# A change to a kernel

A Trainium2 kernel in raw Bass. Each change is traced through the code before it is run; then its result is given, and at the end why.

## The inputs

From the reference program:

~~~python
D_MODEL = 1024
BATCH = 1
SEQ = 256
DEPTH = 1
DEC_BATCH = 8
DEC_SEQ = 4
PAST_LEN = 2048
PAGE_SIZE = 128
N_META = 16
D_HG = D_MODEL // 2
HG_HEADS = 4
HG_DK = D_HG // HG_HEADS
HG_DV = D_HG // HG_HEADS
HG_CHUNK = 16
D_SSM = D_MODEL - D_HG
SSM_GROUP = 16
SSM_GROUPS = D_SSM // SSM_GROUP
SSM_STATE = 64
D_IN = 4 * D_HG + D_SSM
PEER_HEADS = 8
PEER_NKEYS = 128
PEER_EXPERTS = PEER_NKEYS * PEER_NKEYS
PEER_TOPK = 16
PEER_DHALF = 128
PEER_BLOCK = 256
DN_ALPHA = (2.0 * DEPTH) ** 0.25
DN_BETA = (8.0 * DEPTH) ** -0.25
LN_EPS = 1e-5
RMS_EPS = 1e-6
kernel_name = 'hymba_hgrn2_s5_peer_step'
F32 = jnp.float32
~~~

The reference program's inputs, by name, type and shape:

~~~text
x_prompt: float32 [1, 256, 1024]
x_sample: float32 [8, 4, 1024]
state_hgrn: float32 [1, 8, 4, 128, 128]
state_ssm_re: float32 [1, 8, 32, 64]
state_ssm_im: float32 [1, 8, 32, 64]
meta_tokens: float32 [16, 1024]
ln_emb_g: float32 [1024]
ln_emb_b: float32 [1024]
lb_logits: float32 [2, 512]
w_in: float32 [1, 1024, 2560]
b_in: float32 [1, 2560]
hg_norm_g: float32 [1, 512]
ssm_a_re: float32 [1, 32, 64]
ssm_a_im: float32 [1, 32, 64]
ssm_log_dt: float32 [1, 32]
ssm_b_re: float32 [1, 32, 64, 16]
ssm_b_im: float32 [1, 32, 64, 16]
ssm_c_re: float32 [1, 32, 16, 64]
ssm_c_im: float32 [1, 32, 16, 64]
ssm_d: float32 [1, 512]
w_glu: float32 [1, 512, 512]
b_glu: float32 [1, 512]
w_out: float32 [1, 1024, 1024]
ln1_g: float32 [1, 1024]
ln1_b: float32 [1, 1024]
peer_w_q: float32 [1, 1024, 2048]
peer_keys: float32 [1, 8, 2, 128, 128]
peer_u: float32 [1, 16384, 1024]
peer_v: float32 [1, 16384, 1024]
ln2_g: float32 [1, 1024]
ln2_b: float32 [1, 1024]
~~~

## The kernel

This version passes the check below. Parts that the changes do not touch are left out, as marked.

~~~python
from contextlib import ExitStack
import concourse.bass as bass
from concourse import mybir
from concourse.alu_op_type import AluOpType as ALU
ACT = mybir.ActivationFunctionType
F32 = mybir.dt.float32
F32R = mybir.dt.float32r
U8 = mybir.dt.uint8
U32 = mybir.dt.uint32
AX = mybir.AxisListType.X
P = 128
D = 1024
DC = D // P
META, SEQ, NB, NS = 16, 256, 8, 4
NPROMPT = META + SEQ
NSAMP = NB * NS
NT = NPROMPT + NSAMP
TILES = [(0, 128), (128, 128), (256, 48)]
T2P = 16
T2_ROWS = 48
HEADS = 4
DHG = 512
NPAIR = 16
SC = 4
NCH = NT // SC
NCP = NPROMPT // SC
PH = 8
NK = 128
TOPK = 16
NP = NT - META
PTILES = [(0, 128), (128, 128), (256, 32)]
ND = SEQ
NG = 32
QB = 2 * PH
U_ROUND = QB // 4
V_ROUND = U_ROUND + NK // 4
ROUNDS = V_ROUND + NK // 4
V_HALF = 8 * V_ROUND
EXP_ROUND = U_ROUND + 12
G_FIRST = 56
GROUPS = ND // 4
G_ROUND = U_ROUND + G_FIRST // 4
SUM_AT = 104
TAIL = NK - 4
V_ROWS = (QB + NK) * NK
ALPHA = 2.0 ** 0.25
LN_EPS = 1e-5
RMS_EPS = 1e-6
LOWEST = -3.4028234663852886e38
PI_IN = 3.1415925
TWO_PI_HI = 6.28125
TWO_PI_MID = 0.0019350051879882812
TWO_PI_LO = 3.019916050561733e-07
ROUND = 12582912.0
COLS = {}
# ... lines 56 to 58 left out
NCOLS = sum(n for _, n in COLS.values())
def trunk(nc, x_prompt, x_sample, meta, state, cols_in, s5bc, rows_in, masks_in, consts_in,
# ... lines 61 to 63 left out
    with ctx:
        ARENA = 16512
        def at(name, first, shape, dt=F32):
            return nc.alloc_sbuf_tensor_at(name, shape, dt, offset=ARENA + 4 * first)
        def sem(name):
            return ctx.enter_context(nc.semaphore(name))
        bank = [ctx.enter_context(nc.psum_tensor(f"bank{i}", [P, 512], F32)) for i in range(8)]
# ... lines 71 to 107 left out
        iota = at("iota", 40064, [P, P])
# ... lines 109 to 125 left out
        cm_scan = at("cm_scan", 24160, [P, 2, NPAIR, NCP])
        gate_sig = [at(f"gate_sig{t}", first, [P, DHG]) for t, first in enumerate((35552, 36064, 45208))]
        store = at("store", 0, [P, NK, ND])
        xw = at("xw", 40192, [P, 2, DC, NP], F32R)
        raw = at("raw", 44800, [P, 4, D])
        parts = at("parts", 48896, [P, 4, 2, D // 2], F32R)
        scores_s = at("scores_s", 28256, [P, 4, NK])
        idx_f = at("idx_f", 28768, [P, 2, 3, P])
        assert G_FIRST * ND <= 24160
        tk_sc = at("tk_sc", 29536, [P, 2 * PH + 2, TOPK])
        tk_sum = at("tk_sum", 29824, [P, 2 * PH + 2])
        tk_val = at("tk_val", 29856, [P, 4, TOPK])
        tk_idx = at("tk_idx", 29920, [P, 4, TOPK], U32)
        tk_idxf = at("tk_idxf", 29984, [P, 4, TOPK])
        tk_ci = at("tk_ci", 30048, [P, 2, TOPK], U32)
        tk_ab = at("tk_ab", 30080, [P, 2, 2, TOPK], U32)
        tk_abf = at("tk_abf", 30144, [P, 2, 2, TOPK])
        tk_cand = at("tk_cand", 30208, [P, 2, TOPK, TOPK])
        tk_eq = at("tk_eq", 30720, [P, 2, 2, TOPK, TOPK])
        key_s = at("key_s", 31744, [P, 2, NG])
        row_f = at("row_f", 31808, [P, 2, NG])
        sel_s = at("sel_s", 32768, [P, NG])
        row_u = at("row_u", 32800, [P, 2, NG], U32)
        g_s = at("gate_s", 32864, [P, NG])
        a_s = at("a_s", 32896, [P, NG])
        c_s = at("c_s", 32928, [P, NG])
        idx_t = at("idx_t", 32960, [P, 3, ND])
        hot1 = at("hot1", 33728, [P, 2, 4, P])
        hot_g = at("hot_g", 34752, [P, 2, 4, P])
        w_hi = at("w_hi", 33728, [P, 2, ND], F32R)
        w_lo = at("w_lo", 34752, [P, 2, ND], F32R)
        x_s = at("x_samples", 35840, [P, D])
        u_got = [at(f"u_got{k}", 36864 + 1024 * k, [P, D]) for k in range(3)]
        v_got = [at(f"v_got{k}", 36864 + 1024 * k, [P, D]) for k in range(3)] + [at("v_got3", 43264, [P, D])]
        x_res = at("x_res", 40192, [P, 2, D])
        acc_s = at("acc_s", 42240, [P, D])
        iota_ps = bank[4][:, 384:512]
        rows_ln2 = at("rows_ln2", 0, [P, 2, D])
        tail_parts = at("tail_parts", 4096, [P, 4, 2, D // 2], F32R)
        tail_w = at("tail_w", 8192, [P, 2, 2, ND], F32R)
        def v_parts(b, half, a):
            if TAIL <= b < TAIL + 2:
                return tail_parts[:, 2 * (b - TAIL) + half, a, :]
            return parts[:, 2 * (b % 2) + half, a, :]
        def v_weights(b, a):
            if TAIL <= b < TAIL + 2:
                return tail_w[:, b - TAIL, a, :]
            return (w_hi, w_lo)[a][:, b % 2, :]
        taken = [0]
        def vec(n):
            taken[0] += n
            assert taken[0] <= 440
            return small[:, taken[0] - n:taken[0]]
        def col(name):
            a, n = COLS[name]
            return cols[:, a:a + n]
        s5v = [vec(16) for _ in range(22)]
        stats = vec(36)
# ... lines 184 to 187 left out
        JOBS = [("xT", t, i) for t in range(3) for i in range(2)]
# ... lines 189 to 192 left out
        LEVELS = [0, 1, 2, 4, 8, 16, 32, 64]
        def level_tiles(h):
            return [0, 1, 2] if h <= 8 else [0, 1]
        def tiles_before(h):
            return sum(len(level_tiles(k)) for k in LEVELS if 0 < k < h)
        BETWEEN = {h: job for h, job in zip(LEVELS, [("gate", t) for t in range(2)] + [("y", b) for b in range(3)])}
# ... lines 199 to 209 left out
        MIX_ORDER = [2, 0, 1]
# ... lines 211 to 221 left out
        J = {name: n for n, name in enumerate(JOBS)}
# ... lines 223 to 225 left out
        def bank_of(*name):
            return bank[J[name] % 8]
        def computed(eng, *name):
            if name[0] == "Q":
                eng.wait_ge(parts_used, 4 + 2 * (name[1] + 1))
            else:
                eng.wait_ge(ps_full, sum(other[0] != "Q" for other in JOBS[:J[name] + 1]))
        def readout(ins, *name):
            ins.then_inc(ps_read[J[name] % 8], 1)
        def evacuated(eng, *name):
            eng.wait_ge(ps_read[J[name] % 8], J[name] // 8 + 1)
        def x1_parts(t, i, a):
            t0, n = TILES[t]
            m = max(META - t0, 0)
            return (bank_of("x1T", t, i)[:, 0:4 * n].rearrange("p (c n) -> p c n", n=n)[:, :, m:n],
                    xw[:, a, 4 * i:4 * i + 4, t0 + m - META:t0 + n - META])
# ... lines 242 to 286 left out
        ms_ready = sem("ms_ready")
        rms_ready = sem("rms_ready")
        og_ready = sem("og_ready")
        glu_s = sem("glu_s")
        x1_ready = sem("x1_ready")
        xw_ready = sem("xw_ready")
        tk_neg = sem("tk_neg")
        tk_exp = sem("tk_exp")
        idx_ready = sem("idx_ready")
        hi_ready = sem("hi_ready")
        lo_ready = sem("lo_ready")
        parts_used = sem("parts_used")
        gelu_done = sem("gelu_done")
        idxT_full = sem("idxT_full")
        idxT_ready = sem("idxT_ready")
        hots_ready = sem("hots_ready")
        hot_used = sem("hot_used")
        applied = sem("applied")
        copied = sem("copied")
        gelu_bank = sem("gelu_bank")
        u_read = sem("u_read")
        whi_ready = sem("whi_ready")
        wlo_ready = sem("wlo_ready")
        res_back = sem("res_back")
        res_moved = sem("res_moved")
        sel_ready = sem("sel_ready")
        rows_known = sem("rows_known")
        u_row = [sem(f"u_row{k}") for k in range(3)]
        v_row = [sem(f"v_row{k}") for k in range(4)]
        dotted = sem("dotted")
        act_s = sem("act_s")
        c_ready = sem("c_ready")
        v_added = sem("v_added")
        ys_full = sem("ys_full")
        yj_read = sem("yj_read")
        rows2_sem = sem("rows2_sem")
        centred = sem("centred")
        scaled = sem("scaled")
        y_out_ready = sem("y_out_ready")
        y_last_ready = sem("y_last_ready")
        y_sample_ready = sem("y_sample_ready")
        y_full = sem("y_full")
        def chain(eng, s):
            count = [0]
            def link(ins):
                count[0] += 1
                ins.then_inc(s, 1)
                eng.wait_ge(s, count[0])
            return link
        def cmul(eng, link, out, x, a, tmp):
            eng.tensor_tensor(tmp[0], x[0], a[0], ALU.mult)
            eng.tensor_tensor(tmp[1], x[1], a[1], ALU.mult)
            eng.tensor_tensor(tmp[2], x[0], a[1], ALU.mult)
            link(eng.tensor_tensor(tmp[3], x[1], a[0], ALU.mult))
            eng.tensor_tensor(out[0], tmp[0], tmp[1], ALU.subtract)
            link(eng.tensor_tensor(out[1], tmp[2], tmp[3], ALU.add))
        def cmul_conj(eng, link, out, x, a, tmp):
            eng.tensor_tensor(tmp[0], x[0], a[0], ALU.mult)
            eng.tensor_tensor(tmp[1], x[1], a[1], ALU.mult)
            eng.tensor_tensor(tmp[2], x[1], a[0], ALU.mult)
            link(eng.tensor_tensor(tmp[3], x[0], a[1], ALU.mult))
            eng.tensor_tensor(out[0], tmp[0], tmp[1], ALU.add)
            link(eng.tensor_tensor(out[1], tmp[2], tmp[3], ALU.subtract))
        def wide(v, n):
            return v.unsqueeze(2).broadcast_to([P, NPAIR, n])
        masks = mask_words[:, :].bitcast(U8)
        def mask(h, t):
            k = [0, 1, 2, 4, 8, 16].index(h)
            if t < 2:
                m, w, n = masks[:, k * 128:(k + 1) * 128], 128, 128
            else:
                m, w, n = masks[:48, 768 + k * 48:768 + (k + 1) * 48], 48, 48
            return m.unsqueeze(1).broadcast_to([n, HEADS, w])
        w_groups = [(w_in, 2048), (w_in, 512), (w_in, 0), (w_in, 1024), (w_in, 1536),
                    (w_out, 0), (w_out, 512)]
        W_LAST = [("u", 3), ("f", 3), ("q", 3), ("gate", 2), ("gate", 1)]
        W_GROUP = {"u": 0, "f": 1, "q": 2, "v": 3, "gate": 4}
# ... lines 364 to 366 left out
        def side(x, h, t, which):
            t0, n = TILES[t]
            v = x[:, :, t0:t0 + n]
            return v if h == 1 else v.rearrange("p h (b s k) -> p h b s k", s=2, k=h)[:, :, :, which, :]
        def later(x, h, t):
            return side(x, h, t, 1)
        def earlier(x, h, t):
            return side(x, h, t, 0)
# ... lines 375 to 390 left out
        def _(sp):
# ... lines 392 to 396 left out
            def load_w(n):
                if n >= 2:
                    computed(sp, *W_LAST[n - 2])
                w, c0 = w_groups[n]
                sp.dma_start(w_ring[:, n % 2, :, :],
                             w[:, c0:c0 + 512].rearrange("(c p) e -> p c e", p=P)).then_inc(w_loaded[n % 2], 16)
# ... lines 403 to 460 left out
            for g in range(4):
                sp.dma_start(x_s[NG * g:NG * g + NG, :], x_tok[T2P:48, 2, :]).then_inc(res_moved, 16)
            def load_blocks(i, slots=range(4)):
                for s in slots:
                    sp.wait_ge(lo_ready, 8 * i + 2 * (s + 1))
                    sp.dma_start(raw[:, (s + 2) % 4, :], blocks[bass.ds(4 * i + (s + 4), 1)].squeeze(0)
                                 ).then_inc(uv_landed[s], 16)
# ... lines 468 to 478 left out
            sp.wait_ge(y_sample_ready, 1)
            sp.dma_start(y_sample, x_s[0:NG, :]).then_inc(out_sem, 16)
            sp.wait_ge(y_out_ready, 1)
            sp.dma_start(y_prompt[0:P, :], x_res[:, 0, :]).then_inc(out_sem, 16)
# ... lines 483 to 488 left out
        def _(pe):
            def begin(*name):
                n = J[name]
                if n >= 8:
                    pe.wait_ge(ps_read[n % 8], n // 8)
                return bank[n % 8]
            mm = nc.tensor.matmul
            def transposes(name, srcs):
                b = begin(*name)
                for k, (src, n) in enumerate(srcs):
                    last = nc.tensor.transpose(b[:, k * n:(k + 1) * n], src, ident[:n, :n])
                last.then_inc(ps_full, 1)
            def x_transposes(kind, t, halves=(0, 1)):
                t0, n = TILES[t]
                for i in halves:
                    transposes((kind, t, i), [(x_tok[:n, t, (4 * i + c) * P:(4 * i + c + 1) * P], n)
                                              for c in range(4)])
# ... lines 506 to 509 left out
            def weights(n):
                pe.wait_ge(w_loaded[n % 2], 16 * (n // 2 + 1))
                return w_ring[:, n % 2, :, :]
            def project(kind):
                w = weights(W_GROUP[kind])
                for m in range(4):
                    b = begin(kind, m)
                    for c in range(DC):
                        last = mm(b[:, 0:NT], w[:, c, m * P:(m + 1) * P], x_t[:, c, :],
                                  start=c == 0, stop=c == DC - 1)
                    last.then_inc(ps_full, 1)
            def project_tok(kind, t):
                w = weights(W_GROUP[kind])
                t0, n = TILES[t]
                b = begin(kind, t)
                for c in range(DC):
                    last = mm(b[:n, :], x_t[:, c, t0:t0 + n], w[:, c, :], start=c == 0, stop=c == DC - 1)
                last.then_inc(ps_full, 1)
            def pair_products(names, srcs, ws):
                b = [begin(*name) for name in names]
                for c, src in enumerate(srcs):
                    for k in range(2):
                        last = mm(b[k][64 * k:64 * k + T2_ROWS, :], src, ws[k][:, c, :], start=c == 0,
                                  stop=c == DC - 1, tile_position=(0, 64 * k))
                        if c == DC - 1:
                            last.then_inc(ps_full, 1)
# ... lines 536 to 588 left out
            def chunk_outputs(b3):
                for i in range(4):
                    evacuated(pe, "toep", i)
                pe.wait_ge(hin_ready, 1)
                b = begin("y", b3)
                for k, pair in enumerate(range(6 * b3, min(6 * b3 + 6, NPAIR))):
                    o = b[:, k * NCH:(k + 1) * NCH]
                    mm(o, toep[:, pair, :], u4[:, pair, :], start=True, stop=False)
                    for r in range(2):
                        last = mm(o, cpf[:, r, pair, 32:160], h_in[:, r, pair, 0:NCH], start=False, stop=r == 1)
                last.then_inc(ps_full, 1)
# ... lines 600 to 613 left out
            def state_products(t):
                n = TILES[t][1]
                if t == 2:
                    pe.wait_ge(vm_ready, 9)
                evacuated(pe, "kend", t)
                b = begin("S", t)
                for hd in range(HEADS):
                    vv = v_mask[:, 0, hd * P:(hd + 1) * P] if t == 2 else v_tok[:n, t, hd * P:(hd + 1) * P]
                    last = mm(b[:, hd * P:(hd + 1) * P], k_end[:n, t, hd, :], vv, start=True, stop=True)
                last.then_inc(ps_full, 1)
# ... lines 624 to 644 left out
            def sample_outputs(c, g):
                for k in range(2):
                    hd = 2 * k + c
                    o = b[64 * k:64 * k + n, c * P:(c + 1) * P]
                    if g < 0:
                        last = mm(o, att[:n, 2, hd, 0:n], v_tok[:n, 2, hd * P:(hd + 1) * P], start=True,
                                  stop=False, tile_position=(0, 64 * k))
                    else:
                        st = s_samp[:, g - 1, hd, :] if g else s_prompt[:, hd, :]
                        last = mm(o, q_mask[:, g, hd, :], st, start=False, stop=g == 0, tile_position=(0, 64 * k))
                return last
# ... lines 656 to 663 left out
            def sample_state(n):
                j, hd = n // HEADS, n % HEADS
                b = begin("Sb", n)
                mm(b[:, :], k_end[:48, 2, hd, :], v_mask[:, 1 + 4 * j:5 + 4 * j, hd * P:(hd + 1) * P],
                   start=True, stop=True).then_inc(ps_full, 1)
            pe.wait_ge(z_moved, 16 * 16)
            pe.wait_ge(wglu_sem, 16)
# ... lines 671 to 703 left out
            for i in range(2):
                pe.wait_ge(x1_ready, 3 + i)
                x_transposes("x1T", MIX_ORDER[-1], (i,))
            def block_product(b, half, low, cols=NP, second=None):
                for c in range(DC):
                    if c == 4 and second:
                        second()
                    if c % 4 == 0:
                        pe.wait_ge(lo_ready, low(c // 4))
                    w = parts[:, (half + c // 4) % 4, :, (c % 4) * P:(c % 4 + 1) * P]
                    for (a, x) in ((0, 0), (0, 1), (1, 0)):
                        last = mm(b[:, 0:cols], w[:, a, :], xw[:, x, c, 0:cols],
                                  start=(c == 0 and (a, x) == (0, 0)), stop=(c == DC - 1 and a == 1))
                    if c % 4 == 3:
                        last.then_inc(parts_used, 1)
            def inputs_split(i):
                for t in range(3):
                    evacuated(pe, "x1T", t, i)
# ... lines 722 to 740 left out
            def bank_free(k):
                n = max(j for j in range(len(JOBS)) if j % 8 == k)
                pe.wait_ge(ps_read[k], n // 8 + 1)
            def u_block(i, s):
                pe.wait_ge(u_read, 4 * i + (s + 1))
                block_product(bank[(s + 2) % 4], 2 * s, lambda h: 8 * i + (2 * s + h + 1), ND)
            assert J["sc", 3, 2] % 8 == 1
            bank_free(2)
# ... lines 749 to 758 left out
            for s in range(2):
                u_block(G_ROUND - 1, s)
            for t, (t0, n) in enumerate(PTILES[:2]):
                pe.wait_ge(idx_ready, t + 1)
                for a in range(3):
                    last = nc.tensor.transpose(bank[4 + t][:, a * n:(a + 1) * n], idx_f[:n, t, a, :], ident[:n, :n])
                last.then_inc(idxT_full, 1)
            for s in range(2, 4):
                u_block(G_ROUND - 1, s)
            pe.sem_inc(applied, 2)
            pe.sem_inc(copied, 2)
            with pe.Fori(0, GROUPS // 4, 1) as i:
                for s in range(4):
                    turn = s % 2
                    pe.wait_ge(hots_ready, 4 * i + (s + 1))
                    pe.wait_ge(applied, 4 * i + (s + 1))
                    pe.wait_ge(copied, 4 * i + (s + 1))
                    for u in range(4):
                        last = mm(bank[6 + turn][:, u * P:(u + 1) * P], hot1[:, turn, u, :], hot_g[:, turn, u, :],
                                  start=True, stop=True)
                    last.then_inc(hot_used, 1)
                    u_block(i + G_ROUND, s)
            for b in range(G_FIRST + GROUPS, NK):
                u_block(U_ROUND + b // 4, b % 4)
            pe.wait_ge(applied, GROUPS + 2)
            pe.wait_ge(copied, GROUPS + 2)
            def v_block(i, s, first=False):
                pe.wait_ge(wlo_ready, 2 * i + (s + 1))
                for half in range(2):
                    pe.wait_ge(lo_ready, 4 * i + (V_HALF + 2 * s + half + 1))
                    for t in range(2):
                        for k, (w, a) in enumerate(((w_hi, 0), (w_hi, 1), (w_lo, 0))):
                            last = mm(bank[4 + 2 * t + half][:, :], w[:, s, t * P:(t + 1) * P],
                                      parts[:, 2 * s + half, a, :], start=first and k == 0, stop=False,
                                      skip_group_check=True)
                    last.then_inc(parts_used, 1)
            v_block(0, 0, first=True)
            v_block(0, 1)
            with pe.Fori(1, SUM_AT // 2, 1) as i:
# ... lines 798 to 800 left out
            for half in range(2):
                last = mm(bank[0][NG * half:NG * half + NG, :], sel_s[:, :], acc_s[:, half * 512:(half + 1) * 512],
                          start=True, stop=True, tile_position=(0, NG * half))
            last.then_inc(ys_full, 1)
            with pe.Fori(SUM_AT // 2, TAIL // 2, 1) as i:
                for s in range(2):
                    v_block(i, s)
            def tail_products(t, b, half):
                pe.wait_ge(wlo_ready, b + 1)
                pe.wait_ge(lo_ready, V_HALF + 2 * b + half + 1)
                for (w, a) in ((0, 0), (0, 1), (1, 0)):
                    last = mm(bank[4 + 2 * t + half][:, :], v_weights(b, w)[:, t * P:(t + 1) * P], v_parts(b, half, a),
                              start=False, stop=False, skip_group_check=True)
                if b == NK - 1:
                    last.then_inc(y_full, 1)
# ... lines 816 to 822 left out
        def _(act):
            act.dma_start(ident[:, :], consts_in[:, 0:P]).then_inc(consts_sem, 16)
            act.dma_start(lane[:, :], consts_in[:, 2 * P:2 * P + 9 + 2 * DC]).then_inc(consts_sem, 16)
            act.dma_start(iota[:, :], consts_in[:, P:2 * P]).then_inc(consts_sem, 16)
            link = chain(act, ach)
            A = nc.scalar.activation
            def deviation(k, t, n=None, turn=None):
                n = n or TILES[t][1]
                act.wait_ge(ln_var, 3 * k + (t if turn is None else turn) + 1)
                A(rstd[:n, 3 + t:4 + t], rstd[:n, t:t + 1], ACT.Sqrt).then_inc(ln_std, 1)
            def high_part(i, q):
                s = q // 2
                if q % 2 == 0:
                    act.wait_ge(uv_landed[s % 4], 16 * i + 16 * (s // 4 + 1))
                act.wait_ge(parts_used, 8 * i + (q + 1))
                A(parts[:, q % 4, 0, :], raw[:, (s + 2) % 4, (q % 2) * 512:(q % 2 + 1) * 512], ACT.Copy
                  ).then_inc(hi_ready, 1)
# ... lines 840 to 905 left out
            def read_output(t):
                n = TILES[t][1]
                computed(act, "o", t)
                if t == 2:
                    for k in range(2):
                        last = A(o_tok[:n, t, 256 * k:256 * k + 256], bank_of("o", t)[64 * k:64 * k + n, 0:256], ACT.Copy)
                else:
                    last = A(o_tok[:n, t, :], bank_of("o", t)[:n, :], ACT.Copy)
                readout(last, "o", t)
# ... lines 915 to 953 left out
            def read_scores(g):
                for t in range(2):
                    computed(act, "sc", g, t)
                    readout(A(scores[:, t, 4 * g:4 * g + 4, :],
                              bank_of("sc", g, t)[:, :].rearrange("p (m k) -> p m k", k=NK), ACT.Copy), "sc", g, t)
                r = slice(NG * g, NG * g + NG)
                computed(act, "sc", g, 2)
                readout(A(scores_s[r, :, :], bank_of("sc", g, 2)[r, :].rearrange("p (m k) -> p m k", k=NK),
                          ACT.Copy), "sc", g, 2)
# ... lines 963 to 970 left out
            def u_blocks(i, slots=range(4)):
                for s in slots:
                    high_part(i, 2 * s + 4)
                    high_part(i, 2 * s + 5)
                    act.wait_ge(parts_used, 8 * i + (2 * s + 6))
                    A(store[:, bass.ds(4 * i + (s - QB), 1), :].squeeze(1), bank[(s + 2) % 4][:, 0:ND],
                      ACT.Gelu_apprx_tanh).then_inc(u_read, 1)
# ... lines 978 to 988 left out
            def gelu_in_bank(b, n):
                i, s = U_ROUND + b // 4, b % 4
                mine = bank[(s + 2) % 4]
                high_part(i, 2 * s + 4)
                high_part(i, 2 * s + 5)
                act.wait_ge(parts_used, 8 * i + (2 * s + 6))
                if n < ND:
                    A(store[:, b, n:ND], mine[:, n:ND], ACT.Gelu_apprx_tanh).then_inc(gelu_done, 1)
                A(mine[:, 0:n], mine[:, 0:n], ACT.Gelu_apprx_tanh).then_inc(gelu_bank, 1)
            for g in range(GROUPS):
# ... lines 999 to 1003 left out
            for b in range(G_FIRST + GROUPS, NK - 2):
                gelu_in_bank(b, ND)
            act.wait_ge(dotted, NG)
            A(a_s[:, :], a_s[:, :], ACT.Gelu_apprx_tanh).then_inc(act_s, 1)
            act.wait_ge(applied, GROUPS + 2)
# ... lines 1009 to 1013 left out
            def w_high(i, s):
                act.wait_ge(parts_used, 8 * i + (V_HALF + 2 * s + 2))
                A(w_hi[:, s % 2, :], store[:, bass.ds(4 * i + s, 1), :].squeeze(1), ACT.Copy
                  ).then_inc(whi_ready, 1)
            def v_round(i):
                for s in range(2, 6):
                    high_part(i + V_ROUND, 2 * s)
                    high_part(i + V_ROUND, 2 * s + 1)
                    w_high(i, s)
# ... lines 1023 to 1044 left out
        def _(dve):
            link = chain(dve, dch)
            V = dve
            def statistics(x, t, n):
                for i in range(2):
                    last = V.bn_stats(stats[:n, 12 * t + 6 * i:12 * t + 6 * i + 6], x[:, 512 * i:512 * (i + 1)])
                link(last)
                variance(t, n)
            def variance(t, n):
                link(V.bn_aggr(mv[:n, 2 * t:2 * t + 2], stats[:n, 12 * t:12 * t + 12]))
                V.tensor_scalar(rstd[:n, t:t + 1], mv[:n, 2 * t + 1:2 * t + 2], LN_EPS, None,
                                ALU.add).then_inc(ln_var, 1)
            def centre(x, t, n, rows, rows_landed):
                dve.wait_ge(rows_landed, 32)
                link(V.scalar_tensor_tensor(x, x, mv[:n, 2 * t:2 * t + 1], rows[:n, 0, :], ALU.subtract, ALU.mult))
            def scale(x, t, n, rows, turn, ready, pieces=1):
                dve.wait_ge(ln_std, turn)
                link(V.reciprocal(rstd[:n, 3 + t:4 + t], rstd[:n, 3 + t:4 + t]))
                w = D // pieces
                for i in range(pieces):
                    p = slice(w * i, w * i + w)
                    V.scalar_tensor_tensor(x[:, p], x[:, p], rstd[:n, 3 + t:4 + t], rows[:n, 1, p], ALU.mult,
                                           ALU.add).then_inc(ready, 1)
            def layer_norm(x, t, n, rows, k, rows_landed, ready):
                statistics(x, t, n)
                centre(x, t, n, rows, rows_landed)
                scale(x, t, n, rows, 3 * k + t + 1, ready)
            def standardize(t):
                n = TILES[t][1]
                x = x_tok[:n, t, :]
                dve.wait_ge(ln_std, t + 1)
                link(V.reciprocal(rstd[:n, 3 + t:4 + t], rstd[:n, 3 + t:4 + t]))
                V.tensor_scalar(x, x, mv[:n, 2 * t:2 * t + 1], rstd[:n, 3 + t:4 + t], ALU.subtract,
                                ALU.mult).then_inc(x0_ready, 1)
# ... lines 1079 to 1102 left out
            V.tensor_tensor(lbv[:, 0:4], col("lb0"), lbv[:, 20:24], ALU.subtract)
            V.tensor_tensor(lbv[:, 4:8], col("lb1"), lbv[:, 20:24], ALU.subtract).then_inc(lb_arg, 1)
            V.tensor_tensor(den, col("are"), col("are"), ALU.mult)
            link(V.tensor_tensor(t2, col("aim"), col("aim"), ALU.mult))
# ... lines 1107 to 1144 left out
            for m in range(HEADS):
                evacuated(dve, "f", m)
                oml = lbv[:, 16 + m:17 + m]
                V.tensor_scalar(f_t[:, m, :], f_t[:, m, :], oml, lbv[:, 8 + m:9 + m], ALU.mult, ALU.add)
                V.tensor_scalar(k_t[:, m, :], k_t[:, m, :], oml, None, ALU.mult).then_inc(f_pre, 1)
            dve.wait_ge(f_pre, 4)
            V.tensor_copy(pre[:, :, :], f_t[:, :, :])
# ... lines 1152 to 1157 left out
            X = [x_s5[:, r, :, :] for r in range(2)]
            G = [g_s5[:, r, :, :] for r in range(2)]
            H = [h_in[:, r, :, :] for r in range(2)]
            R = [rot[:, r, :, :] for r in range(2)]
            T = [cm_scan[:, r, :, :] for r in range(2)]
# ... lines 1163 to 1211 left out
            def read_between(kind, k):
                b = bank_of(kind, k)
                computed(dve, kind, k)
                if kind == "gate":
                    n = TILES[k][1]
                    last = V.tensor_tensor(gate[:n, k, :], b[:n, :], rows_v[:n, 1, :], ALU.add)
                else:
                    n = min(6, NPAIR - 6 * k)
                    a = slice(6 * k, 6 * k + n)
                    last = V.tensor_tensor(z4[:, a, :], b[:, 0:n * NCH].rearrange("p (a n) -> p a n", n=NCH),
                                           du[:, a, :], ALU.add)
                readout(last, kind, k)
            for m in range(HEADS):
                evacuated(dve, "q", m)
            for lv, h in enumerate(LEVELS[1:]):
# ... lines 1227 to 1240 left out
                V.tensor_tensor(sv[:, :, :, 0, :], sv[:, :, :, 0, :],
                                pv[:, :, :, 1, h - 1:h].broadcast_to(shape), ALU.mult).then_inc(suf_ready, 1)
                dve.wait_ge(suf_ready, lv + 1)
                if h == LEVELS[-1]:
# ... lines 1245 to 1277 left out
            def sample_state(n):
                j, hd = n // HEADS, n % HEADS
                if hd == 0:
                    dve.wait_ge((s0_scaled, s0_scaled_late)[j], 1)
                computed(dve, "Sb", n)
                sg = s_samp[:, 4 * j:4 * j + 4, hd, :]
                readout(V.tensor_tensor(sg, sg, bank_of("Sb", n)[:, :].rearrange("p (g v) -> p g v", v=P), ALU.add),
                        "Sb", n)
# ... lines 1286 to 1304 left out
            def x1_low(t):
                for i in range(2):
                    src, dst = x1_parts(t, i, 1)
                    dve.wait_ge(xw_ready, 2 * MIX_ORDER.index(t) + i + 1)
                    readout(V.tensor_tensor(dst, src, x1_parts(t, i, 0)[1].bitcast(F32), ALU.subtract), "x1T", t, i)
            def residual_input(t):
                n = TILES[t][1]
                link(V.tensor_tensor(x_tok[:n, t, :], x_tok[:n, t, :], rows_emb[:n, 0, :], ALU.mult))
                link(V.tensor_tensor(x_tok[:n, t, :], x_tok[:n, t, :], rows_emb[:n, 1, :], ALU.add))
# ... lines 1314 to 1378 left out
            def prompt_group(g):
                for t in range(2):
                    evacuated(dve, "sc", g, t)
                    retrieve(scores[:, t, 4 * g:4 * g + 4, :], tk_sc[:, PH * t + 2 * g:PH * t + 2 * g + 2, :],
                             idx_f[:, t, 0:2, 32 * g:32 * g + 32])
# ... lines 1384 to 1388 left out
            for c in range(2):
                link(V.scalar_tensor_tensor(row_f[:, c, :], key_s[:, c, :], float(NK), key_s[:, 1 - c, :],
                                            ALU.mult, ALU.add))
            link(V.tensor_scalar(row_f[:, 1, :], row_f[:, 1, :], float(V_ROWS), None, ALU.add))
            V.tensor_copy(row_u[:, :, :], row_f[:, :, :]).then_inc(rows_known, 1)
            V.reduce_sum(sel_s[:, :], ident[:, :].rearrange("p (g t) -> p t g", t=NG), AX).then_inc(sel_ready, 1)
            prompt_group(2)
            prompt_group(3)
            link(V.tensor_copy(tk_sum[:, :], tk_sc[:, :, 0:1].squeeze(2)))
            V.tensor_tensor(tk_sc[:, :, :], tk_sc[:, :, :],
                            tk_sum[:, :].unsqueeze(2).broadcast_to([P, 2 * PH + 2, TOPK]),
                            ALU.subtract).then_inc(tk_neg, 1)
            dve.wait_ge(tk_exp, 1)
            link(V.reduce_sum(tk_sum[:, :], tk_sc[:, :, :], AX))
            link(V.reciprocal(tk_sum[:, :], tk_sum[:, :]))
            for t in range(2):
                V.tensor_tensor(idx_f[:, t, 2, :].rearrange("p (h k) -> p h k", k=TOPK),
                                tk_sc[:, PH * t:PH * t + PH, :],
                                tk_sum[:, PH * t:PH * t + PH].unsqueeze(2).broadcast_to([P, PH, TOPK]),
                                ALU.mult).then_inc(idx_ready, 1)
            link(V.tensor_tensor(g_s[:, :].rearrange("p (h k) -> p h k", k=TOPK), tk_sc[:, 2 * PH:2 * PH + 2, :],
                                 tk_sum[:, 2 * PH:2 * PH + 2].unsqueeze(2).broadcast_to([P, 2, TOPK]), ALU.mult))
            dve.wait_ge(idxT_full, 2)
            for t, (t0, n) in enumerate(PTILES[:2]):
                V.tensor_copy(idx_t[:, :, t0:t0 + n], bank[4 + t][:, 0:3 * n].rearrange("p (a n) -> p a n", n=n))
            V.tensor_copy(iota_ps, iota[:, :]).then_inc(idxT_ready, 1)
            dve.wait_ge(idxT_ready, 1)
            def hots(g):
                if g >= 2:
                    dve.wait_ge(hot_used, g - 1)
                for u in range(4):
                    n = 4 * g + u
                    V.tensor_scalar(hot1[:, g % 2, u, :], iota_ps, idx_t[:, 0, n:n + 1], None, ALU.is_equal)
                    last = V.tensor_scalar(hot_g[:, g % 2, u, :], iota_ps, idx_t[:, 1, n:n + 1], idx_t[:, 2, n:n + 1],
                                           ALU.is_equal, ALU.mult)
                last.then_inc(hots_ready, 1)
            def gate_block(b, n):
                dve.wait_ge(gelu_bank, b - G_FIRST + 1)
                V.tensor_tensor(store[:, b, 0:n], store[:, b, 0:n], bank[(b + 2) % 4][:, 0:n], ALU.mult).then_inc(u_read, 1)
            def apply(g):
                b = G_FIRST + g
                dve.wait_ge(copied, g + 3)
                if g == 0:
                    dve.wait_ge(u_read, 4 + QB + G_FIRST)
                else:
                    dve.wait_ge(gelu_done, g)
                st = store[:, 0:b, 4 * g:4 * g + 4]
                V.tensor_tensor(st, st, bank[6 + g % 2][:, :].rearrange("p (t j) -> p j t", j=NK)[:, 0:b, :],
                                ALU.mult).then_inc(applied, 1)
            def dot(k):
                dve.wait_ge(u_row[k % 3], 16 * (k // 3 + 1))
                V.tensor_tensor_reduce(u_got[k % 3][:, :], u_got[k % 3][:, :], x_s[:, :], 1.0, 0.0,
                                       ALU.mult, ALU.add, accum_out=a_s[:, k:k + 1]).then_inc(dotted, 1)
            dve.wait_ge(res_moved, 16 * 8)
            hots(0)
            for g in range(GROUPS):
                if g + 1 < GROUPS:
                    hots(g + 1)
                if g > 0:
                    gate_block(G_FIRST + g - 1, 4 * g)
                apply(g)
                if g % 2 == 0:
                    dot(g // 2)
            for b in range(G_FIRST + GROUPS - 1, NK - 2):
                gate_block(b, ND)
            dve.wait_ge(act_s, 1)
            V.tensor_tensor(c_s[:, :], a_s[:, :], g_s[:, :], ALU.mult).then_inc(c_ready, 1)
            def w_low(b):
                dve.wait_ge(whi_ready, b + 1)
                V.tensor_tensor(v_weights(b, 1), store[:, b, :], v_weights(b, 0).bitcast(F32), ALU.subtract
                                ).then_inc(wlo_ready, 1)
            w_low(0)
            w_low(1)
            for b in range(NK - 2, NK):
                gate_block(b, ND)
            dve.wait_ge(lo_ready, V_HALF + 4)
            dve.wait_ge(parts_used, V_HALF + 4)
            dve.wait_ge(c_ready, 1)
            def add_row(k):
                dve.wait_ge(v_row[k % 4], 16 * (k // 4 + 1))
                if k == 0:
                    V.tensor_scalar(acc_s[:, :], v_got[0][:, :], c_s[:, 0:1], None, ALU.mult).then_inc(v_added, 1)
                else:
                    dve.wait_ge(v_added, k)
                    V.scalar_tensor_tensor(acc_s[:, :], v_got[k % 4][:, :], c_s[:, k:k + 1], acc_s[:, :], ALU.mult,
                                           ALU.add).then_inc(v_added, 1)
            xs = x_s[0:NG, :]
            for n in range(2, NK):
                for half in range(2):
                    dve.wait_ge(hi_ready, V_HALF + 2 * n + half + 1)
                    V.tensor_tensor(v_parts(n, half, 1), raw[:, (n + 2) % 4, half * 512:half * 512 + 512],
                                    v_parts(n, half, 0).bitcast(F32), ALU.subtract).then_inc(lo_ready, 1)
                w_low(n)
                if n % 3 == 2 and 0 <= n // 3 - 2 < NG:
# ... lines 1483 to 1515 left out
        def _(pool):
            link = chain(pool, pch)
            G = pool
            G.memset(w1[:, :, :, :, :, :].rearrange("p r a j g c -> p (r a j g c)"), 0.0).then_inc(zeroed, 1)
            G.memset(c_pow[:, :, :, :, :, :].rearrange("p r a t g c -> p (r a t g c)"), 0.0).then_inc(zeroed, 1)
            pool.wait_ge(x0_ready, 3)
            G.memset(toep[:, :, :].rearrange("p a s -> p (a s)"), 0.0).then_inc(zeroed, 1)
            pool.wait_ge(abar_ready, 1)
            pool.wait_ge(cols_sem, 32)
            p4 = [pool_tmp[:, k, :].rearrange("p (a c) -> p a c", c=16) for k in range(4)]
            G.tensor_copy(c_cmp[:, 0, :, 0, :], s5raw[:, 2, :, :])
            link(G.tensor_scalar(c_cmp[:, 1, :, 0, :], s5raw[:, 3, :, :], -1.0, None, ALU.mult))
            for t in range(4):
                cmul_conj(G, link, (c_cmp[:, 0, :, t + 1, :], c_cmp[:, 1, :, t + 1, :]),
                     (c_cmp[:, 0, :, t, :], c_cmp[:, 1, :, t, :]), (wide(ar, 16), wide(ai, 16)), p4)
            pool.wait_ge(zeroed, 2)
            for g in range(2):
                h = slice(64 * g, 64 * g + 64)
# ... lines 1534 to 1537 left out
            last.then_inc(cpow_ready, 1)
            pool.wait_ge(cpow_ready, 1)
            rp = [pool_tmp[:, 0, 224:240], pool_tmp[:, 1, 224:240]]
            rq = [pool_tmp[:, 2, 224:240], pool_tmp[:, 3, 224:240]]
# ... lines 1542 to 1561 left out
            G.sem_inc(rot_ready, 1)
            pool.wait_ge(w1_ready, 1)
            pool.wait_ge(hin_ready, 1)
            G.memset(att[:, :, :, :].rearrange("p t h s -> p (t h s)"), 0.0).then_inc(zeroed, 1)
            G.memset(q_mask[:, :, :, :].rearrange("p g h s -> p (g h s)"), 0.0).then_inc(zeroed, 1)
            pool.wait_ge(f_pre, 4)
            for lv, h in enumerate(LEVELS[1:]):
                if lv:
                    pool.wait_ge(suf_ready, lv)
                for t in level_tiles(h):
                    t0, n = TILES[t]
                    if lv:
                        computed(pool, "att", LEVELS[lv], t)
                    G.tensor_tensor(earlier(k_dec, h, t), earlier(k_t, h, t), earlier(suf, h, t), ALU.mult
                                    ).then_inc(k_decayed, 1)
            pool.wait_ge(zeroed, 5)
            pool.wait_ge(q_decayed, tiles_before(P) + 1)
            G.tensor_copy(q_mask[:, 0, :, 0:T2P], q_dec[:, :, 2 * P:NPROMPT])
            for b in range(NB):
                c = T2P + NS * b
                last = G.tensor_copy(q_mask[:, 1 + b, :, c:c + NS], q_dec[:, :, 2 * P + c:2 * P + c + NS])
            last.then_inc(qm_ready, 1)
            computed(pool, "o", 2)
            tot = pre[:, :, NPROMPT:NT].rearrange("p h (b j) -> p b h j", j=NS)[:, :, :, NS - 1:NS]
            for b in range(NB // 2):
                last = G.tensor_tensor(s_samp[:, b, :, :], s_samp[:, b, :, :],
                                       tot[:, b, :, :].broadcast_to([P, HEADS, P]), ALU.mult)
            last.then_inc(s0_scaled, 1)
            def low_part(i, q):
                pool.wait_ge(hi_ready, 8 * i + (q + 1))
                G.tensor_tensor(parts[:, q % 4, 1, :], raw[:, (q // 2 + 2) % 4, (q % 2) * 512:(q % 2 + 1) * 512],
                                parts[:, q % 4, 0, :].bitcast(F32), ALU.subtract).then_inc(lo_ready, 1)
            def fetch_u(k):
                if k >= 3:
                    pool.wait_ge(dotted, k - 2)
                G.indirect_dma_start(u_got[k % 3][:, :], None, u_rows,
                                     bass.IndirectOffsetOnAxis(ap=row_u[:, 0, k:k + 1], axis=0)
                                     ).then_inc(u_row[k % 3], 16)
            with pool.Fori(0, G_ROUND, 1) as i:
                for q in range(8):
                    low_part(i, q)
            pool.wait_ge(rows_known, 1)
            pool.wait_ge(res_moved, 16 * 8)
            for k in range(2):
                fetch_u(k)
            for b in range(G_FIRST, NK + 2):
                low_part(U_ROUND + b // 4, 2 * (b % 4))
                low_part(U_ROUND + b // 4, 2 * (b % 4) + 1)
                k = 2 + (b - G_FIRST) // 2
                if b % 2 == 1 and k < NG:
                    fetch_u(k)
            rows_v_all = blocks.rearrange("b p d -> (b p) d")
            pool.wait_ge(dotted, NG)
            for k in range(NG):
                if k == 3:
                    pool.wait_ge(parts_used, V_HALF + 4)
                if k >= 4:
                    pool.wait_ge(v_added, k - 3)
                G.indirect_dma_start(v_got[k % 4][:, :], None, rows_v_all,
                                     bass.IndirectOffsetOnAxis(ap=row_u[:, 1, k:k + 1], axis=0)
                                     ).then_inc(v_row[k % 4], 16)
            pool.wait_ge(rows2_sem, 32)
            pool.wait_ge(scaled, 1)
            G.tensor_tensor(x_res[:, 0, :], x_res[:, 0, :], rows_ln2[:, 1, :], ALU.add).then_inc(y_out_ready, 1)
def kernel(x_prompt, x_sample, state_hgrn, state_ssm_re, state_ssm_im, meta_tokens, ln_emb_g, ln_emb_b,
# ... lines 1627 to 1632 left out
    def arr(a):
        return np.asarray(a)
    def by_chunk(v):
        return arr(v).reshape(-1, P).T
    def by_state(a):
        a = arr(a)
        a = a.reshape((NPAIR, 2, 64) + a.shape[2:])
        return np.moveaxis(a, 0, 2).reshape((P, NPAIR) + a.shape[3:])
    b_in0 = arr(b_in)[0]
    log_dt = np.repeat(arr(ssm_log_dt)[0][:, None], 64, axis=1)
    d_rows = np.tile(arr(ssm_d)[0].reshape(NPAIR, 32).T, (SC, 1))
# ... lines 1644 to 1657 left out
    last = [m & ((h < 4) | ((s < T2P) & (t < T2P))) for m, h in zip(full, (0, 1, 2, 4, 8))]
# ... lines 1659 to 1661 left out
    consts = np.concatenate([np.eye(P), np.tile(np.arange(P), (P, 1)), group[:, None] == np.arange(9)[None, :],
# ... lines 1663 to 1677 left out
    args = [nc.dram_tensor(k, a.shape, mybir.dt.from_np(a.dtype), kind="ExternalInput").ap()
            for k, a in arrays.items()]
    args += [nc.dram_tensor(f"out_{k}", sh, F32, kind="ExternalOutput").ap() for k, sh in outs.items()]
# ... lines 1681 to 1687 left out
~~~

## The check

Each version is built for the chip and then run in the instruction-level simulator with its race detector on. The run must end, and the outputs must be finite and agree with the reference within bounds. A version can fail by a data race, a semaphore race, a deadlock, NaN or inf, wrong values, a read of memory that it has not written, or a refusal by the build. The simulator fills memory that was never written with NaN and refuses most reads of bytes that still belong to an earlier tile. The race detector takes semaphore waits and drains, with what follows from them, as order. Queue order serves between TensorE's matmuls and transposes, except in the row-tile case below; on another engine it does not order a compute instruction's write after an earlier compute instruction's read, whatever the distance. It also counts as data races, when nothing orders them, two engines on one PSUM bank and 32-partition quadrant, reads included; two matmuls from different row tiles of one tiling mode into one bank and quadrant; and two Pool instructions in which different Q7 cores both read or both write the same 16 partitions, the cores being counted from each operand's start partition. A wait on an engine's compute instruction covers its earlier compute instructions. Most reads of SBUF or PSUM bytes last written under another tensor's name are refused, padding included.

## Change 1, to the kernel above

~~~diff
--- before.py
+++ after.py
@@ -6,6 +6,7 @@
 F32 = mybir.dt.float32
 F32R = mybir.dt.float32r
 U8 = mybir.dt.uint8
+BF16 = mybir.dt.bfloat16
 U32 = mybir.dt.uint32
 AX = mybir.AxisListType.X
 P = 128
@@ -149,9 +150,14 @@
         g_s = at("gate_s", 32864, [P, NG])
         a_s = at("a_s", 32896, [P, NG])
         c_s = at("c_s", 32928, [P, NG])
-        idx_t = at("idx_t", 32960, [P, 3, ND])
-        hot1 = at("hot1", 33728, [P, 2, 4, P])
-        hot_g = at("hot_g", 34752, [P, 2, 4, P])
+        hot1 = at("hot1", 32960, [P, 2, 4, P], BF16)
+        hot_g = at("hot_g", 33472, [P, 2, 4, 3, P], BF16)
+        gate_rest = at("gate_rest", 33472, [P, 2, ND])
+        gate_pair = at("gate_pair", 35008, [P, ND, 3, 2], BF16)
+        idx_pair = at("idx_pair", 40192, [P, 2, DC, 2 * NP], BF16)[:, :, :, 2 * ND:].rearrange(
+            "p a c (j w) -> p a c j w", w=2)
+        hot_low = at("hot_low", 52760, [P, 4, P], BF16)
+        iota_h = at("iota_h", 53016, [P, P], BF16)
         w_hi = at("w_hi", 33728, [P, 2, ND], F32R)
         w_lo = at("w_lo", 34752, [P, 2, ND], F32R)
         x_s = at("x_samples", 35840, [P, D])
@@ -159,7 +165,6 @@
         v_got = [at(f"v_got{k}", 36864 + 1024 * k, [P, D]) for k in range(3)] + [at("v_got3", 43264, [P, D])]
         x_res = at("x_res", 40192, [P, 2, D])
         acc_s = at("acc_s", 42240, [P, D])
-        iota_ps = bank[4][:, 384:512]
         rows_ln2 = at("rows_ln2", 0, [P, 2, D])
         tail_parts = at("tail_parts", 4096, [P, 4, 2, D // 2], F32R)
         tail_w = at("tail_w", 8192, [P, 2, 2, ND], F32R)
@@ -299,6 +304,7 @@
         gelu_done = sem("gelu_done")
         idxT_full = sem("idxT_full")
         idxT_ready = sem("idxT_ready")
+        hot_low_ready = sem("hot_low_ready")
         hots_ready = sem("hots_ready")
         hot_used = sem("hot_used")
         applied = sem("applied")
@@ -774,8 +780,9 @@
                     pe.wait_ge(applied, 4 * i + (s + 1))
                     pe.wait_ge(copied, 4 * i + (s + 1))
                     for u in range(4):
-                        last = mm(bank[6 + turn][:, u * P:(u + 1) * P], hot1[:, turn, u, :], hot_g[:, turn, u, :],
-                                  start=True, stop=True)
+                        for k in range(3):
+                            last = mm(bank[6 + turn][:, u * P:(u + 1) * P], hot1[:, turn, u, :], hot_g[:, turn, u, k, :],
+                                      start=k == 0, stop=k == 2)
                     last.then_inc(hot_used, 1)
                     u_block(i + G_ROUND, s)
             for b in range(G_FIRST + GROUPS, NK):
@@ -1409,18 +1416,50 @@
             link(V.tensor_tensor(g_s[:, :].rearrange("p (h k) -> p h k", k=TOPK), tk_sc[:, 2 * PH:2 * PH + 2, :],
                                  tk_sum[:, 2 * PH:2 * PH + 2].unsqueeze(2).broadcast_to([P, 2, TOPK]), ALU.mult))
             dve.wait_ge(idxT_full, 2)
-            for t, (t0, n) in enumerate(PTILES[:2]):
-                V.tensor_copy(idx_t[:, :, t0:t0 + n], bank[4 + t][:, 0:3 * n].rearrange("p (a n) -> p a n", n=n))
-            V.tensor_copy(iota_ps, iota[:, :]).then_inc(idxT_ready, 1)
+            def gates(t):
+                return bank[4 + t][:, 2 * P:3 * P]
+            def in_pairs(x):
+                return x.unsqueeze(2).broadcast_to([P, P, 2])
+            def part(t, k):
+                return gate_pair[:, P * t:P * t + P, k, :]
+            rest = [[gate_rest[:, k, P * t:P * t + P] for t in range(2)] for k in range(2)]
+            V.tensor_copy(iota_h[:, :], iota[:, :])
+            for t in range(2):
+                for a in range(2):
+                    V.tensor_copy(idx_pair[:, a, 4 * t:4 * t + 4, :, :],
+                                  bank[4 + t][:, a * P:a * P + P].rearrange("p (c j) -> p c j", j=32).unsqueeze(3)
+                                  .broadcast_to([P, 4, 32, 2]))
+                last = V.tensor_copy(part(t, 0), in_pairs(gates(t)))
+            link(last)
+            for t in range(2):
+                last = V.tensor_tensor(rest[0][t], gates(t), part(t, 0)[:, :, 0:1].squeeze(2), ALU.subtract)
+            link(last)
+            for t in range(2):
+                last = V.tensor_copy(part(t, 1), in_pairs(rest[0][t]))
+            link(last)
+            for t in range(2):
+                last = V.tensor_tensor(rest[1][t], rest[0][t], part(t, 1)[:, :, 0:1].squeeze(2), ALU.subtract)
+            link(last)
+            for t in range(2):
+                last = V.tensor_copy(part(t, 2), in_pairs(rest[1][t]))
+            last.then_inc(idxT_ready, 1)
             dve.wait_ge(idxT_ready, 1)
             def hots(g):
                 if g >= 2:
                     dve.wait_ge(hot_used, g - 1)
-                for u in range(4):
-                    n = 4 * g + u
-                    V.tensor_scalar(hot1[:, g % 2, u, :], iota_ps, idx_t[:, 0, n:n + 1], None, ALU.is_equal)
-                    last = V.tensor_scalar(hot_g[:, g % 2, u, :], iota_ps, idx_t[:, 1, n:n + 1], idx_t[:, 2, n:n + 1],
-                                           ALU.is_equal, ALU.mult)
+                n = 4 * g
+                lanes = iota_h[:, :].rearrange("p (c w) -> p c w", w=2).unsqueeze(1).broadcast_to([P, 4, P // 2, 2])
+                def index(a):
+                    return idx_pair[:, a, n // 32, n % 32:n % 32 + 4, :].unsqueeze(2).broadcast_to([P, 4, P // 2, 2])
+                def pairs(x):
+                    return x.rearrange("p u (c w) -> p u c w", w=2)
+                V.tensor_tensor(pairs(hot_low[:, :, :]), lanes, index(1), ALU.is_equal).then_inc(hot_low_ready, 1)
+                V.tensor_tensor(pairs(hot1[:, g % 2, :, :]), lanes, index(0), ALU.is_equal)
+                dve.wait_ge(hot_low_ready, g + 1)
+                for k in range(3):
+                    last = V.tensor_tensor(pairs(hot_g[:, g % 2, :, k, :]), pairs(hot_low[:, :, :]),
+                                           gate_pair[:, n:n + 4, k, :].unsqueeze(2).broadcast_to([P, 4, P // 2, 2]),
+                                           ALU.mult)
                 last.then_inc(hots_ready, 1)
             def gate_block(b, n):
                 dve.wait_ge(gelu_bank, b - G_FIRST + 1)
~~~

### Trace

1. Hunks in order.
   - Names: adds `BF16`.
   - SBUF map: removes `idx_t`, moves `hot1` to 32960 in bf16, and moves `hot_g` to 33472 with a third axis of 3. It adds `gate_rest`, `gate_pair`, `idx_pair` (over `xw`), `hot_low` at 52760 and `iota_h` at 53016.
   - PSUM: removes `iota_ps` in bank 4.
   - Semaphores: adds `hot_low_ready`.
   - PE loop: three matmuls per `u` instead of one, into banks 6 and 7.
   - DVE setup: splits the gates into three bf16 parts, and makes index pairs and a bf16 iota.
   - `hots(g)`: six-instruction-style wide comparisons and products through a shared `hot_low`, replacing eight `tensor_scalar` instructions.

2. Low addresses, in 4-byte words.
   - `hot1` has 2·4·128 = 1024 bf16 elements, or 512 words: 32960 to 33472. `c_s` ends at 32928 + 32 = 32960.
   - `hot_g` has 3072 elements, or 1536 words: 33472 to 35008.
   - `gate_rest` is 512 words inside `hot_g`.
   - `gate_pair` has 1536 elements, or 768 words: 35008 to 35776, below `x_s` at 35840.
   
   These fit.

3. `gate_rest` and `hot_g` share bytes. Can `hots(0)` overwrite `gate_rest` while it is still read? The last reads are `part(t, 2)`, whose second copy does `last.then_inc(idxT_ready, 1)`, and `dve.wait_ge(idxT_ready, 1)` stands before `hots(0)`. That wait also covers the first copy and the `iota_h` write. Each stage before it ends in `link(last)`. Closed.

4. `idx_pair` over `xw`: `xw` is 2·8·288 = 4608 words, 40192 to 44800. A bf16 row has 576 elements, and `2 * ND:` = 512 leaves 64, which are 32 tokens times 2. Eight `c` rows hold 256 tokens. Tile t fills `4 * t:4 * t + 4`; token 128 is read at c = 4, j = 0, which agrees. The u blocks read `xw[..., 0:256]`, which is disjoint from words 256 to 287. Earlier full-width products precede the transposes behind `idxT_full`, on which DVE waits. A group of four starts at `n % 32` of at most 28, so its slice stays in one row. Closed.

5. Later users of the region: `w_hi` (33728) overlies `hot_g`, and `w_lo` (34752 to 35264) overlies `hot_g` and `gate_pair`. ACT waits `applied` at `GROUPS + 2` = 66, which needs `apply(63)`, after the last hot matmul and after the DVE instructions of `hots(63)`. `w_low` waits `whi_ready`. Ordered.

6. Operand legality: `hot1` and `hot_g` are both bf16 in the matmul, with 128 columns per product. Flags are `start=k == 0, stop=k == 2`, with each column range opened and closed before the next, so clearing the bank's bits at the next `u` loses no unfinished sum. The DVE patterns are a partition plus at most three dims. Indices up to 127 are exact in bf16, and the gate is rebuilt from three parts. Values are sound if memory is.

7. High addresses: `parts` is [P, 4, 2, 512] in F32R at 48896, so 4096 words, ending at 52992. `hot_low` has 512 bf16 elements, or 256 words: 52760 to 53016. Is that below the end of `parts`? Yes, by 232 words. Slot 3, a = 1 begins at 48896 + 3·1024 + 512 = 52480, so `hot_low` covers its columns 280 to 511. `iota_h` at 53016 to 53080 is above `parts`. The end of the region, 16512 + 4·53080 = 228832 bytes, is under 229376. Whether a left-out tensor lies there is not printed.

8. Is slot 3 live while `hot_low` is? `low_part(i, q)` writes `parts[:, q % 4, 1, :]`, so q = 3 and q = 7 write slot 3, and PE's `block_product` reads `parts[:, (half + c // 4) % 4, ...]`, slot 3 for odd s. At `hots(0)`, DVE has waited `idxT_full` 2, which covers PE's blocks s = 0, 1 of round `G_ROUND - 1`. Pool's q = 7 of that round waits only on `hi_ready`, which hangs on `parts_used`, and nothing in it hangs on DVE's `hot_low`. DVE does not wait for that write or for PE's reading of it in u_block s = 3. So a DVE write meets a Pool write and PE reads on the same bytes, unordered. During the 64 groups this recurs. Whichever write lands last also decides whether PE or DVE reads bytes under the other name.

9. `hot_low` by itself: it has one slot, while `hot1` and `hot_g` have two. `hots(0)` writes it, increments `hot_low_ready` to 1, waits for 1, then issues three products that read it; only the third increments `hots_ready`. The loop then calls `hots(1)` at once. `if g >= 2` is false, so no wait occurs, and the first instruction writes `hot_low` again. Does anything order this write after the three reads? `hot_low_ready` covers only the earlier write, and DVE never waits on `hots_ready`. The check does not take queue order on DVE for a write after a read. That is an unordered pair on every schedule.

10. A middle trip, g = 10: `hot_used` 9 covers group 8's products, since PE waited `hots_ready` 9. The reads of `hots(9)` need `hot_used` 10 or another wait. `apply(8)` between them waits `copied` 11 and `gelu_done` 8; `copied` values belong to the gelu stream or left-out lines, but in trip 1 none of these waits exists. The last trip, g = 63, has the same shape.

11. Counts: `hot_low_ready` reaches g + 1 exactly once per trip, on DVE alone, and `hots_ready` still rises once per group. `hot_used` still rises once per group on the last matmul. No wait lacks its increment, so no deadlock arises from the change.

12. Weighing: two faults stand, both unordered accesses. The overlap of `hot_low` with `parts` slot 3 could also show as wrong-name reads or bad values. The rewrite of `hot_low` in `hots(1)` behind the reads of `hots(0)` is certain on every schedule and comes at the very start of the group phase. The race detector is expected to report a data race first, with a refused read of foreign bytes as the main alternative.

Verdict before the run: it fails with a data race (chance of passing: 3 in 100).

### Result

The version read memory that it had not written, or went out of bounds.

~~~text
RuntimeError: Attempt to read data for sbuf tensor parts_111 (id: 68) accessed memory that's potentially conflicting with
  - hot_low_136 (line 68, 
~~~

## Trying a fix

Steps 7 and 8 found it: the refused `parts_111` read concerns bytes owned by `hot_low_136`, placed at 52760 before `parts` ends at 52992. The message is cut after `line 68,`. Storage outside `parts` is needed; `hot_g`'s third part, guarded by `hot_used`, also mends step 9's rewrite.

~~~diff
--- before.py
+++ after.py
@@ -157,5 +157,4 @@
         idx_pair = at("idx_pair", 40192, [P, 2, DC, 2 * NP], BF16)[:, :, :, 2 * ND:].rearrange(
             "p a c (j w) -> p a c j w", w=2)
-        hot_low = at("hot_low", 52760, [P, 4, P], BF16)
         iota_h = at("iota_h", 53016, [P, P], BF16)
         w_hi = at("w_hi", 33728, [P, 2, ND], F32R)
@@ -1454,11 +1453,16 @@
                 def pairs(x):
                     return x.rearrange("p u (c w) -> p u c w", w=2)
-                V.tensor_tensor(pairs(hot_low[:, :, :]), lanes, index(1), ALU.is_equal).then_inc(hot_low_ready, 1)
+                low = pairs(hot_g[:, g % 2, :, 2, :])
+                V.tensor_tensor(low, lanes, index(1), ALU.is_equal).then_inc(hot_low_ready, 1)
                 V.tensor_tensor(pairs(hot1[:, g % 2, :, :]), lanes, index(0), ALU.is_equal)
-                dve.wait_ge(hot_low_ready, g + 1)
+                dve.wait_ge(hot_low_ready, 2 * g + 1)
                 for k in range(3):
-                    last = V.tensor_tensor(pairs(hot_g[:, g % 2, :, k, :]), pairs(hot_low[:, :, :]),
+                    if k == 2:
+                        dve.wait_ge(hot_low_ready, 2 * g + 2)
+                    last = V.tensor_tensor(pairs(hot_g[:, g % 2, :, k, :]), low,
                                            gate_pair[:, n:n + 4, k, :].unsqueeze(2).broadcast_to([P, 4, P // 2, 2]),
                                            ALU.mult)
+                    if k == 1:
+                        last.then_inc(hot_low_ready, 1)
                 last.then_inc(hots_ready, 1)
             def gate_block(b, n):
~~~

No write of the comparison touches `parts` any more. The comparison fills part 2 of its `hot_g` slot after `hot_used`; parts 0 and 1 read it, and part 2 is multiplied in place only after count `2 * g + 2` covers both reads. The counts rise by two per group, so no wait starves. The remaining risk is `iota_h` at 53016: a left-out tensor may lie there, or another fault may have been hidden. Chance of passing: 80 in 100.

The patched version passed the check.

The run confirms that with the patch the check reports no fault; it does not prove the two hunks apart, and the version was not run on a chip. The patch cures the overlap and the rewrite. It gives up the separate `hot_low` and lets the third product start only after the second has finished. "After `hot_used`" in the forecast is false for the first two groups: `if g >= 2`.

## Why change 1 failed

The rule that decides is the check's own: most reads of SBUF or PSUM bytes last written under another tensor's name are refused. Before the change, no tensor that `hots` used lay in `parts`. The comparisons went to two-slot tensors that `hot_used` guarded from the third group on.

By the check's rules, DVE's queue order does not put a write after an earlier read. The shared scratch therefore also needed a wait or a drain between its readers and its next writer.

A chip could be harmed too by the overlap (not run). By the code, comparison results can replace low parts of the weights: no printed wait orders the write of `hots(0)` against Pool's write of slot 3 for `u_block(G_ROUND - 1, 3)` or PE's read of it.

The trace in hindsight. Step 12 went wrong, in its ranking, and with it the verdict's "data race". Steps 7 and 8 had the overlap, the 232 words and the read "under the other name", but step 12 put "The rewrite of `hot_low` in `hots(1)`" first because it was certain. It assumed without checking that a certain race is reported before a refused read. The printed code does not settle which report comes first.

Step 9's fault stands by the check's rule for a write after an earlier read. The patched version removes it: the comparison goes into a two-slot tensor, and a second count of `hot_low_ready` orders the in-place product after the two reads. No run reported this fault, so the results neither confirm nor refute it, and its harm on a chip is not run. Step 1's "six-instruction-style" is a miscount: `hots` issues two comparisons and three products, five instructions.

To carry over. When a change places a scratch tensor at a fixed address, compute its range and that of each tensor that is live at that time. If a read under the old name can follow the new write, with no write under the old name in between, weigh the refused read at least as heavily as a race elsewhere.
